# A change to a kernel

A Trainium2 kernel in raw Bass. Each change is traced through the code before it is run; then its result is given, and at the end why.

## The inputs

From the reference program:

~~~python
D_MODEL = 1024
BATCH = 1
SEQ = 512
DEPTH = 2
HEAD_DIM = 64
N_Q_HEADS = 8
N_KV_HEADS = 2
GQA_GROUP = N_Q_HEADS // N_KV_HEADS
WINDOW = 128
ROPE_THETA = 10000.0
RET_HEADS = 4
RET_QK_DIM = 128
RET_V_DIM = 2 * RET_QK_DIM
RET_CHUNK = 128
RET_THETA = 10000.0
D_FF = 4 * D_MODEL
EPS = 1e-6
ATT_Q = N_Q_HEADS * HEAD_DIM
ATT_KV = N_KV_HEADS * HEAD_DIM
RET_QK = RET_HEADS * RET_QK_DIM
RET_V = RET_HEADS * RET_V_DIM
SPLIT_SIZES = (ATT_Q, ATT_KV, ATT_KV, RET_QK, RET_QK, RET_V, RET_V, D_MODEL, D_MODEL)
W_IN = sum(SPLIT_SIZES)
SPLIT_POINTS = tuple(int(v) for v in np.cumsum(SPLIT_SIZES)[:-1])
CHUNK = 64
Q_BLOCK = 128
ATT_HEADS = 8
ATT_HEAD_DIM = 64
IDX_HEADS = 8
IDX_DIM = 64
TOPK_MAX = 256
ROPE_THETA_2 = 500000.0
ROPE_FRACTION_DIV = 4
GLA_HEADS = 4
GLA_DK = 128
GLA_DV = 256
GLA_GATE_RANK = 16
GLA_TAU = 16.0
D_FF_2 = 2816
CONV_WIDTH = 3
LN_EPS = 1e-5
DN_ALPHA = (2.0 * DEPTH) ** 0.25
DN_BETA = (8.0 * DEPTH) ** -0.25
IDXQ_WIDTH = IDX_HEADS * IDX_DIM
def setup_inputs(seed=0):
    out = dict(first_inputs(seed))
    for name, value in second_inputs(seed + 1).items():
        if name != "x":
            out[name + "_2"] = value
    return out
def setup_inputs(seed=0):
    import zlib
    import numpy as np
    out = dict(_drawn_inputs(seed))
    spreads = {}
    factors = {'sinks': 6.766,
     'gla_b_gate_2': 4.4,
     'gla_norm_g_2': 8.0,
     'b_mix_out_2': 2.699,
     'conv_b_2': 6.002}
    for name, (base, spread) in spreads.items():
        noise = np.random.default_rng([zlib.crc32(name.encode()), seed]).standard_normal(out[name].shape)
        drawn = base * np.exp(spread * noise) if base else spread * noise
        out[name] = __import__('jax').numpy.asarray(drawn.astype(out[name].dtype))
    for name, factor in factors.items():
        out[name] = (out[name] * factor).astype(out[name].dtype)
    return out
~~~

## The kernel

This version passes the check below. Parts that the changes do not touch are left out, as marked.

~~~python
from contextlib import ExitStack
import numpy as np
import concourse.bass as bass
from concourse import mybir
F32 = mybir.dt.float32
F32R = mybir.dt.float32r
I32 = mybir.dt.int32
ALU = mybir.AluOpType
ACT = mybir.ActivationFunctionType
AX = mybir.AxisListType.X
P = 128
D = 1024
S = 512
DEPTH = 2
KD = D // P
NB = S // P
# ... lines 17 to 20 left out
PANEL = 2048
HD = 64
WINDOW = 128
RET_HEADS, RET_QK, RET_V = 4, 128, 256
D_FF = 4 * D
FF1_GROUPS = 8
# ... lines 27 to 32 left out
NPA = 33 + 4 * FF1_GROUPS
NPB = 39 + 3 * FF2_GROUPS
NPANELS = DEPTH * (NPA + NPB)
CREDIT = 8
def _panel(rows):
    kt = rows.shape[0] // P
# ... lines 39 to 41 left out
def _stream(i):
    out = []
    for l in range(DEPTH):
        w = i["w_in"][l]
        q, k, v, rq, rk, rv, rg, ga, gb = np.split(w, [512, 640, 768, 1280, 1792, 2816, 3840, 4864], axis=1)
# ... lines 47 to 88 left out
VA = dict(g_mix=0, g_mlp=8, sinks=16)
VB = dict(gla_g=0, b_mix=8, ln1_g=16, ln1_b=24, ln2_g=32, ln2_b=40, conv_b=48, conv_w=92, g_final=224)
VW = 232
# ... lines 92 to 95 left out
        a[:, 0:8] = _tiles(i["g_mix"][l])
# ... lines 97 to 108 left out
CW = 1796
def _constants():
# ... lines 111 to 117 left out
    scale = RET_QK ** -0.5
# ... lines 119 to 132 left out
    rot = np.zeros((2, P, 2, S), f)
# ... lines 134 to 144 left out
SWAP_A = [r ^ 16 for r in range(32)]
SWAP_R = [r ^ 1 for r in range(32)]
SWAP_B = [(r + 8) % 16 if r < 16 else r for r in range(32)]
class Steps:
    def __init__(self, eng, name, sem, marks, sems):
        self.eng, self.name, self.sem, self.marks, self.sems = eng, name, sem, marks, sems
        self.n = 0
    def after(self, *names, own=True):
        need = {}
        for name in names:
            if name is None or (name not in self.marks and not self.marks.get("complete")):
                continue
            who, n = self.marks[name]
            need[who] = max(need.get(who, 0), n)
        if own:
            need[self.name] = self.n
        for who, n in need.items():
            if n > 0:
                self.eng.wait_ge(self.sems[who], n)
    def done(self, instruction, *name):
        instruction.then_inc(self.sem, 1)
        self.n += 1
        if name:
            self.marks[name if len(name) > 1 else name[0]] = (self.name, self.n)
def program(nc, stream, x_in, consts_in, rot_in, vec_in, wgate_in, pos_in, out, marks):
    ctx = ExitStack()
    with ctx:
        def sb(name, shape, dt=F32):
            return ctx.enter_context(nc.sbuf_tensor(name, shape, dt))
        def sem(name):
            return ctx.enter_context(nc.semaphore(name))
        X = sb("x", [P, KD, S])
        XH, XL = sb("x_hi", [P, KD, S], F32R), sb("x_lo", [P, KD, S], F32R)
# ... lines 178 to 181 left out
        RAW = sb("w_raw", [P, 2, PANEL])
# ... lines 183 to 188 left out
        TMP = sb("tmp", [P, 4, S])
        CT = sb("ct", [P, CW])
        ROT = sb("rotary", [P, 2, S])
        VEC = sb("vec", [P, 2, VW])
        ST = sb("stats", [P, 108])
        WG = sb("w_gate", [P, S])
        PS = ctx.enter_context(nc.psum_tensor("ps", [P, 8, S], F32))
        raw_full = [sem("raw_full0"), sem("raw_full1")]
# ... lines 197 to 207 stand in the diff
            return AR[:, a:a + n, :]
        G = unit(20, 8)
        SB = unit(0, 8)
        n_consts = [0]
        def const_dma(eng, dst, src, name):
            if n_consts[0]:
                eng.wait_ge(const_loaded, 16 * n_consts[0])
            eng.dma_start(dst, src).then_inc(const_loaded, 16)
            n_consts[0] += 1
            marks[name] = ("const", 16 * n_consts[0])
        def at_a(l):
            n = NPA * l
            return dict(q=n, kv=n + 1, rq=n + 3, rk=n + 5, ga=n + 7, rv0=n + 11, wa=n + 12, rv=n + 13, gb=n + 21, wb=n + 25,
                        wo=n + 29, ff=n + 33)
# ... lines 222 to 229 left out
            return PANEL // 2 if c == at_b(1)["misc"] else PANEL
        def high(c):
            return OWN_H[own_place[c]] if c in own_place else WH[:, c % 2, :]
        def low(c):
# ... lines 234 to 245 stand in the diff
                        .then_inc(raw_full[s], 16)
            for k in range(KD):
                sp.wait_ge(sems["act"], marks.get(("b", DEPTH - 1, "ln2_x", k), ("act", 1))[1])
                sp.dma_start(out.rearrange("(k p) s -> p k s", p=P)[:, k, :], X[:, k, :]).then_inc(stored, 16)
            sp.wait_ge(stored, 16 * KD)
        @block.gpsimd
        def _(pool):
            pool.sem_inc(lo_ready, 2)
            def low_half(first, i, j):
                c = first + j
                for o in range(0, columns_used(c), S):
                    if o % (2 * S) == 0:
                        pool.wait_ge(hi_ready, 4 * i + 2 * c + o // (2 * S) + 1)
# ... lines 259 to 265 stand in the diff
                        low_half(first, i, 0)
                        low_half(first, i, 1)
                for c in range(end - (end - first) % 2, min(end + 2, NPANELS)):
                    low_half(c, 0, 0)
                first = end + 2
        def bases(t, l):
            if t == "a":
                return 4 * FF1_GROUPS * l, 8 * FF1_GROUPS * l, 4 * FF1_GROUPS * l
            g1, g2 = FF1_GROUPS * DEPTH, FF2_GROUPS * l
            return 4 * (g1 + g2), 8 * (g1 + g2), 4 * g1 + 2 * g2
# ... lines 276 to 316 left out
        def over_step(t, i, per_pair):
            first = sum(step_sizes(t)[:i])
# ... lines 319 to 332 left out
        def run(work, n=1):
            for _ in range(n):
                next(work, None)
# ... lines 336 to 360 left out
        def _(pe):
            T = Steps(pe, "pe", sems["pe"], marks, sems)
# ... lines 363 to 378 left out
            def gemm_tiles(n, kt, ms, xh, xl, ready, name, halves=False, columns=slice(0, S)):
                pe.wait_ge(lo_ready, n + 3)
                for m in range(ms):
                    b = next_bank(name(m))
                    T.after(bank_reader[b], own=False)
                    for k in range(kt):
                        if m == 0:
                            T.after(ready(k), own=False)
                        if halves and k == kt // 2:
                            yield
                        c = (k * ms + m) * P
                        mm = split_products(PS[:, b, columns], k, k == kt - 1, high(n)[:, c:c + P], low(n)[:, c:c + P],
                                            xh[:, k, columns], xl[:, k, columns])
                    T.done(mm, *name(m))
                    bank_reader[b] = ("read",) + name(m)
                    if m == ms - 1:
                        marks[("panel", n)] = marks[name(m)]
                    yield
            def gemm(*args, columns=slice(0, S)):
                for _ in gemm_tiles(*args, columns=columns):
# ... lines 399 to 409 stand in the diff
                        high_products(PS[:, banks[m], columns], k, WH[:, s, c:c + P], WL[:, s, c:c + P], xh[:, k, columns])
                    T.after(ready(k), own=False)
                    for m in range(ms):
                        c = (k * ms + m) * P
                        mm = pe.matmul(PS[:, banks[m], columns], WH[:, s, c:c + P], xl[:, k, columns], start=False, stop=(k == kt - 1))
                        if k == kt - 1:
                            T.done(mm, *name(m))
                            bank_reader[banks[m]] = ("read",) + name(m)
                        elif read and m == ms - 1:
                            T.done(mm, *read(k))
                marks[("panel", n)] = marks[name(ms - 1)]
            def gemm_two(n, banks, ready, high_ready, name, columns):
                for p in range(2):
                    pe.wait_ge(lo_ready, n + p + 3)
# ... lines 424 to 442 left out
            def tok_tiles(n, ready, name, halves=False):
                s = n % 2
                pe.wait_ge(lo_ready, n + 3)
# ... lines 446 to 475 left out
            def token_sums(acc, bank, ready, name):
                T.after(ready, bank_reader[bank], own=False)
                for c in range(NB):
                    mm = pe.matmul(PS[:, bank, c:c + 1], acc[:, c * P:(c + 1) * P], CT[:, 128:129], start=True, stop=True)
                T.done(mm, *name)
# ... lines 481 to 512 left out
            def spread(bank, ready, name, column=104):
                T.after(ready, bank_reader[bank], own=False)
                for c in range(column, column + NB):
                    o = (c - column) * P
                    mm = pe.matmul(PS[:, bank, o:o + P], ST[:, c:c + 1].broadcast_to([P, P]), CT[:, 0:128],
                                   start=True, stop=True)
                T.done(mm, *name)
            def inverse_deviation(bank, t, l, which):
                T.after((t, l, which + "_acc", KD - 2), bank_reader[bank], own=False)
                token_columns(TMP[:, 2, :], bank, P, True, False)
                T.after((t, l, which + "_sq", KD - 1), own=False)
                T.done(token_columns(TMP[:, (KD - 1) % 2, :], bank, P, False), t, l, which + "_ms")
                bank_reader[bank] = (t, l, which + "_root")
                keep_clock(bank + 1, 1)
                spread(bank + 1, (t, l, which + "_inverse"), (t, l, which + "_spread"))
                bank_reader[bank + 1] = (t, l, which + "_scaled", KD - 1)
                keep_clock(bank, 2)
# ... lines 530 to 585 left out
            def mixer_gemms(l, w, t, gates):
# ... lines 587 to 590 left out
                for p in range(4):
                    if p:
                        gemm(w["wb"] + p, KD, 2, YH, YL, lambda k: (t, l, "r_lo", k), lambda m: (t, l, "wb", 2 * p + m))
                    else:
                        gemm_first(w["wb"], KD, 2, YH, YL, lambda k: (t, l, "r_lo", k), lambda m: (t, l, "wb", m),
                                   high_ready=lambda k: (t, l, "r_hi", k))
# ... lines 597 to 606 left out
            def ffn(l, t, ff, groups, kt, base_t, base_d, base_h, h_ready, behind_panel=None, behind_tile=None):
# ... lines 608 to 610 left out
                def first_up():
                    pe.wait_ge(up_read, base_t)
                    for p in range(2):
                        pe.wait_ge(lo_ready, ff + p + 3)
# ... lines 615 to 632 left out
                def up(g, s):
                    n = up_panel(ff, g, per)
                    slot = (up_panel(ff, s if isinstance(g, int) else s + 2, per)) % 2
                    for p in range(2):
                        pe.wait_ge(lo_ready, n + p + 3)
                        if isinstance(g, int) and g == 0 and p == 0:
                            if l or t == "b":
                                pe.wait_ge(up_read, base_t)
# ... lines 641 to 651 left out
                        for m in range(2):
# ... lines 653 to 655 left out
                            if not (isinstance(g, int) and g == 0 and l == 0):
                                pe.wait_ge(up_read, base_t + 4 * g + j - 3)
# ... lines 658 to 666 left out
                def down(g, s):
                    n = down_panel(ff, g, per, groups)
                    slot = down_panel(ff, s if isinstance(g, int) else s + 2, per, groups if isinstance(g, int) else 99) % 2
                    pe.wait_ge(hid_lo, base_h + kt * (g + 1))
                    ms = 16 // kt
                    for p in range(kt * 8 // 16):
                        pe.wait_ge(lo_ready, n + p + 3)
                        for m in range(ms):
                            d = p * ms + m
                            pe.wait_ge(down_added, CREDIT + base_d + 8 * g + d - 3)
# ... lines 677 to 683 left out
                def down_pair(g):
# ... lines 685 to 692 left out
                    pe.wait_ge(hid_lo, base_h + 2 * (g + 1))
                    pe.wait_ge(lo_ready, n + 3)
                    for d in range(4):
                        pe.wait_ge(down_added, CREDIT + base_d + 8 * g + d - 3)
                        part(d, 0)
                    pe.wait_ge(hid_lo, base_h + 2 * (g + 2))
                    pe.wait_ge(lo_ready, n + 4)
                    for d in range(4):
                        part(d, 1).then_inc(down_full, 2)
                    for d in range(4, 8):
                        pe.wait_ge(down_added, CREDIT + base_d + 8 * g + 2 * (d - 3))
# ... lines 704 to 724 left out
                        down(g, g)
                    elif g == groups - 2:
                        down_pair(g)
# ... lines 728 to 735 stand in the diff
                    marks[("panel", end - 2)] = ("down_full", done - 4)
                else:
                    for b in range(4, 8):
                        bank_reader[b] = (t, l, "ffn_out")
                    for k in range(KD):
                        marks[(t, l, "ffn_out", k)] = ("down_added", done - 2 * (KD - 1 - k))
                    marks[("panel", end - 1)] = ("up_full", base_t + 4 * groups)
                    marks[("panel", end - 2)] = ("up_full", base_t + 4 * groups - 2)
# ... lines 744 to 766 stand in the diff
                    for p in range(4):
                        yield from gemm_tiles(w["ga"] + p, KD, 2, XH, XL, h_ready, lambda m: (t, l, "ga", 2 * p + m), True)
                    yield from tok_tiles(w["rv0"], h_ready, lambda m: (t, l, "rv", 0, m), True)
                attention(pairs_a(l), l, t, fillers())
                for p in range(2):
                    if p:
                        gemm(w["wa"] + p, 4, 4, YH, YL, lambda k: (t, l, "ao_lo", k), lambda m: (t, l, "wa", 4 * p + m))
                    else:
                        gemm_first(w["wa"], 4, 4, YH, YL, lambda k: (t, l, "ao_lo", k), lambda m: (t, l, "wa", m),
                                   high_ready=lambda k: (t, l, "ao_hi", k))
# ... lines 777 to 834 left out
            for l in range(DEPTH):
                w, t = at_b(l), "b"
                T.after("consts_b", own=False)
                h_ready = lambda k: (t, l, "x_lo", k)
# ... lines 839 to 883 left out
                for p in range(2):
                    if p:
                        gemm(w["wa"] + p, 4, 4, YH, YL, lambda k: (t, l, "ao_lo", k), lambda m: (t, l, "wa", 4 * p + m))
                    else:
                        gemm_first(w["wa"], 4, 4, YH, YL, lambda k: (t, l, "ao_lo", k), lambda m: (t, l, "wa", m),
                                   high_ready=lambda k: (t, l, "ao_hi", k))
# ... lines 890 to 923 left out
                for h in range(GLA_HEADS):
# ... lines 925 to 929 left out
                    def kv(c):
# ... lines 931 to 969 left out
        def _(act):
            A = Steps(act, "act", sems["act"], marks, sems)
            def hi(c, k=0, i=0, used=None):
                if not k and c >= NPANELS:
                    return
                s = c % 2
                act.wait_ge(raw_full[s], 16 * (c // 2 + 1) + 8 * k * i)
                if used is not None:
                    act.wait_ge(*used)
                elif c >= 2 and c not in own_place:
                    act.wait_ge(*panel_used(c - 2))
                wh = WH[:, s, :] if k else high(c)
                for o in range(0, columns_used(c), 2 * S):
                    act.activation(wh[:, o:o + 2 * S], RAW[:, s, o:o + 2 * S], ACT.Copy)\
                       .then_inc(hi_ready, PANEL // columns_used(c))
# ... lines 985 to 987 left out
            def hi_own(t, l, c):
                rot = next_rot(l, t)
# ... lines 990 to 994 left out
            def split_hi(dst, src, after, name, own=True):
                A.after(*after, own=own)
                A.done(act.activation(dst, src, ACT.Copy), *name)
# ... lines 998 to 1002 left out
            def norm_squares(t, l, which, x_ready):
                return squares(lambda k: X[:, k, :], KD, lambda k: TMP[:, k % 2, :], x_ready,
                               lambda k: (t, l, which + "_acc", max(k - 2, 1)) if k >= 2 else None, (t, l, which + "_sq"))
# ... lines 1006 to 1009 left out
            def attention(pairs, l, t, fillers):
                steps = steps_of(pairs, t)
                last = len(steps) - 1
                def exponentials(i):
# ... lines 1014 to 1016 left out
                    for u in range(n):
                        for v in range(2):
# ... lines 1019 to 1022 left out
                            A.done(act.activation(e, e, ACT.Exp, bias=ST[:, h + 4:h + 5],
                                                  scale=-1.0, accum_out=ST[:, h + 8:h + 9]), t, l, "exp", i)
# ... lines 1025 to 1067 left out
            def mixer_gemms(l, w, t, gates, squared=iter(())):
                rot = next_rot(l, t)
# ... lines 1070 to 1095 left out
                for p in range(3):
                    hi(w["wo"] + p + 1)
                    if p and t == "a":
                        run(squared, 2)
                hi_own(t, l, w["ff"])
                if t == "b":
# ... lines 1102 to 1108 stand in the diff
                downs = per - 2
                def up_used(g, p):
                    return up_full, base_t + 4 * g + 2 * (p + 1)
                def down_used(g, p):
# ... lines 1113 to 1131 left out
                def up(gc, gi, i):
# ... lines 1133 to 1136 left out
                    for p in range(2):
# ... lines 1138 to 1144 left out
                        if kt == 2 and p == 1:
                            for m in range(2):
                                act.wait_ge(up_read, t0 + m + 1)
                                if not (gi == 0 and gc == 0):
                                    act.wait_ge(hid_ready, base_h + 2 * g + m - 1)
                                act.activation(AR[:, 4 + m, :], AR[:, m, :], ACT.Gelu_apprx_tanh).then_inc(gelu_done, 1)
                        for m in range(2):
                            j = 2 * p + m
                            if kt == 2:
                                act.wait_ge(up_full, t0 + j + 1)
                                if not (gi == 0 and gc == 0):
                                    if p == 0:
                                        act.wait_ge(gelu_done, base_c // 2 + 2 * g)
                                    else:
                                        act.wait_ge(hid_ready, base_h + 2 * g)
                                ch = 2 * g + m + (2 * FF2_GROUPS if p else 0)
                                tap, bias = VB["conv_w"] + 88 + ch, VB["conv_b"] + ch
                                act.activation(AR[:, j, :], PS[:, j, :], ACT.Identity, scale=VEC[:, l % 2, bass.ds(tap, 1)],
                                               bias=VEC[:, l % 2, bass.ds(bias, 1)]).then_inc(conv_begun, 1)
                                if final and j == 2:
                                    hi(down_panel(ff, gc, per, groups))
                            if kt == 4:
                                act.wait_ge(up_read, t0 + j + 1)
                                if not (gi == 0 and gc == 0 and base_h == 0):
                                    act.wait_ge(hid_lo, base_h + 4 * g + j - 3)
                                act.activation(AR[:, 4 + j, :], AR[:, j, :], ACT.Square).then_inc(hid_ready, 1)
                        if kt == 4:
                            for m in range(2):
                                j = 2 * p + m
                                act.wait_ge(hid_ready, base_h + 4 * g + j + 1)
                                if not (gi == 0 and gc < 2):
                                    act.wait_ge(down_full, CREDIT + base_d + 8 * (g - 1))
                                act.activation(YH[:, 4 * buf + j, :], AR[:, 4 + j, :], ACT.Copy).then_inc(hid_hi, 1)
                    if kt == 2:
                        act.wait_ge(hid_ready, base_h + 2 * g + 2)
                        if not (gi == 0 and gc == 0) and not final:
                            next_panel(gc - 1, gi, i)
                        for m in range(2):
                            if not (gi == 0 and gc < 2):
                                act.wait_ge(down_full, CREDIT + base_d + 8 * (g - 1))
                            act.activation(YH[:, 2 * buf + m, :], AR[:, 6 + m, :], ACT.Copy).then_inc(hid_hi, 1)
# ... lines 1186 to 1190 left out
                def next_panel(gc, gi, i):
                    last = gi == 0 and gc == groups - 1
                    nxt_up = not (gi == 0 and gc >= groups - 2)
                    if nxt_up:
                        hi_up(gc + 2, gi, i, 0)
# ... lines 1196 to 1201 stand in the diff
                A.after()
                up(0, 0, 0)
                trips = (groups - (2 if kt == 2 else 1)) // 2
# ... lines 1205 to 1216 left out
                    down(g, 0, 0)
            def warm_root():
                A.after("eps")
# ... lines 1220 to 1235 stand in the diff
                    if to_x and k == 4:
                        hi(second_panel + 1, used=panel_used(second_panel - 3))
# ... lines 1238 to 1264 stand in the diff
                        read((t, l, "rqk", 2 * p + m), AR[:, 6 + 2 * p + m, :])
                        yield
                def filler_reads():
# ... lines 1268 to 1279 left out
                for _ in retention_reads(0):
                    pass
                if l == 0:
                    const_dma(act, VEC[:, 1, :], vec_in[1], "vec1")
                A.after((t, l, "roped", 3))
# ... lines 1285 to 1290 stand in the diff
                        read((t, l, "rv", h, m), values_a(h)[:, m, :], ACT.Copy, (t, l, "ao_lo", 3),
                             (t, l, "r_out", h - 2, 1) if h >= 2 else None)
                        yield
# ... lines 1294 to 1329 left out
                squared = norm_squares(t, l, "n2", lambda k: ("read", t, l, "wo", k))
                mixer_gemms(l, w, t, gates, squared)
                def stream_hi(k):
                    A.after(("read", t, l, "wo", k), (t, l, "merged_read", k))
                    g = VA["g_mlp"] + k
                    A.done(act.activation(XH[:, k, :], X[:, k, :], ACT.Copy, scale=VEC[:, l % 2, g:g + 1]), t, l, "h2_hi", k)
# ... lines 1336 to 1338 left out
                for k in range(6, KD):
                    stream_hi(k)
                for _ in squared:
                    pass
                warm_root()
# ... lines 1344 to 1352 stand in the diff
            for l in range(DEPTH):
                w, t = at_b(l), "b"
                const_dma(act, WG[:, :], wgate_in[l], ("w_gate", l))
# ... lines 1356 to 1532 left out
        def _(dve):
            V = Steps(dve, "dve", sems["dve"], marks, sems)
# ... lines 1535 to 1537 left out
            def lo(dst, src, high, after, name, own=True):
                V.after(*after, own=own)
                V.done(dve.tensor_tensor(dst, src, high.bitcast(F32), ALU.subtract), *name)
            def rope(x, swap, name, after, part=TMP[:, 2, :], columns=slice(0, S)):
                V.after(*after)
                V.done(dve.stream_shuffle(part, x, swap))
                V.after()
                V.done(dve.tensor_tensor(part, part, ROT[:, 1, columns], ALU.mult))
                V.after()
                V.done(dve.tensor_tensor(x, x, ROT[:, 0, columns], ALU.mult))
                V.after()
                V.done(dve.tensor_tensor(x, x, part, ALU.add), *name)
            def inverse_root(after):
# ... lines 1551 to 1557 stand in the diff
                    yield
            def square_sums(t, l, which):
                return sums(lambda k: TMP[:, k % 2, :], lambda k: (t, l, which + "_sq", k), (t, l, which + "_acc"))
            def shift(t, l, which, k):
# ... lines 1562 to 1564 left out
            def layer_tile(t, l, which, m):
# ... lines 1566 to 1570 left out
                for k in added.get(m, ()):
                    V.after((t, l, which + "_sq", k - 1), (t, l, which + "_sq", k))
                    V.done(dve.tensor_tensor(TMP[:, 1, :], square_of(which, 0) if k == 1 else TMP[:, 1, :],
                                             square_of(which, k), ALU.add), t, l, which + "_sq_sum")
# ... lines 1575 to 1580 stand in the diff
                spread_bank = 7 if which == "n2" else 5
                def dst(k):
                    return X[:, k, :] if to_x else TMP[:, k % 2, :]
                def hi_name(k):
                    return ("b", 0, "x_hi", k) if to_x else (t, l, h + "_hi", k)
                def lo_name(k):
                    return ("b", 0, "x_lo", k) if to_x else (t, l, h + "_lo", k)
                gains = VEC[:, 1 if to_x else l % 2, gain:gain + KD]
                for k in range(KD + 1):
                    if k < KD:
                        V.after(*[hi_name(k - 2), lo_name(k - 2)] if k >= 2 else [(t, l, which + "_spread")], own=False)
                        V.done(dve.scalar_tensor_tensor(dst(k), X[:, k, :], gains[:, k:k + 1], PS[:, spread_bank, :],
                                                        ALU.mult, ALU.mult), t, l, which + "_scaled", k)
                    if k:
                        j = k - 1
                        lo(XL[:, j, :], dst(j), XH[:, j, :], [hi_name(j)], lo_name(j), own=False)
            def attention(pairs, l, t, beside):
# ... lines 1598 to 1616 left out
                def normalise(i):
# ... lines 1618 to 1620 left out
                    sums = ST[:, c + 8:c + 8 + 2 * n]
# ... lines 1622 to 1675 left out
            def mixer_gemms(l, t):
                rot = next_rot(l, t)
# ... lines 1678 to 1694 left out
                adding = square_sums(t, l, "n2") if t == "a" else iter(())
# ... lines 1696 to 1713 left out
            def ffn(l, t, groups, kt, base_t, base_d, base_h, adding):
# ... lines 1715 to 1720 left out
                def up(gc, gi, i):
                    g = gc + gi * i
                    buf = gc % 2
                    first = gi == 0 and gc == 0
                    for p in range(2):
                        if kt == 2:
                            for m in range(2):
                                j = 2 * p + m
                                ch = 2 * g + m + (2 * FF2_GROUPS if p else 0)
                                for tap in (1, 2):
# ... lines 1731 to 1736 left out
                                    ins = dve.scalar_tensor_tensor(AR[:, j, tap:S], PS[:, j, 0:n], wv, AR[:, j, tap:S],
                                                                   ALU.mult, ALU.add)
                                    ins.then_inc(tap_added if tap == 1 else up_read, 1)
                        if kt == 4:
                            for m in range(2):
                                j = 2 * p + m
                                dve.wait_ge(up_full, base_t + 4 * g + j + 1)
                                if first and j == 0:
                                    V.after((t, l, "n2_spread_read"))
                                if not (first and base_h == 0):
                                    dve.wait_ge(hid_ready, base_h + 4 * g + j - 3)
                                dve.scalar_tensor_tensor(AR[:, j, :], PS[:, j, :], 0.0, TMP[:, 2, :], ALU.max, ALU.mult)\
                                   .then_inc(up_read, 1)
                            for m in range(2):
                                j = 2 * p + m
                                dve.wait_ge(hid_hi, base_h + 4 * g + j + 1)
                                dve.tensor_tensor(YL[:, 4 * buf + j, :], AR[:, 4 + j, :], YH[:, 4 * buf + j, :].bitcast(F32),
                                                  ALU.subtract).then_inc(hid_lo, 1)
                    if kt == 2:
                        for m in range(2):
                            dve.wait_ge(gelu_done, base_c // 2 + 2 * g + m + 1)
                            dve.wait_ge(up_read, base_t + 4 * g + 3 + m)
                            if not first:
                                dve.wait_ge(hid_lo, base_h + 2 * g + m - 1)
# ... lines 1761 to 1765 left out
                def hidden_lo(gc, gi, i, m):
                    g, k = gc + gi * i, 2 * (gc % 2) + m
                    dve.wait_ge(hid_hi, base_h + 2 * g + m + 1)
                    dve.tensor_tensor(YL[:, k, :], AR[:, 6 + m, :], YH[:, k, :].bitcast(F32), ALU.subtract).then_inc(hid_lo, 1)
                def down(gc, gi, i):
                    g = gc + gi * i
                    for m in range(8):
                        dve.wait_ge(down_full, CREDIT + base_d + 8 * g + m + 1)
                        dve.wait_ge(down_added, CREDIT + base_d + 8 * g + m - 7)
                        dve.tensor_tensor(X[:, m, :], X[:, m, :], PS[:, 4 + m % 4, :], ALU.add).then_inc(down_added, 1)
# ... lines 1776 to 1780 left out
                def down_pair(g):
                    for m in range(8):
                        dve.wait_ge(down_full, CREDIT + base_d + 8 * g + 2 * m + 2)
                        dve.wait_ge(down_added, CREDIT + base_d + 8 * g + m - 7)
                        dve.tensor_tensor(X[:, m, :], X[:, m, :], PS[:, 4 + m % 4, :], ALU.add).then_inc(down_added, 2)
                        dve.wait_ge(down_added, CREDIT + base_d + 8 * g + 2 * m + 2)
# ... lines 1787 to 1798 left out
                        down(g, 0, 0)
                    elif g == groups - 2:
                        down_pair(g)
# ... lines 1802 to 1820 stand in the diff
                             YSCR[:, KD + 7, :])
                        yield
                attention(pairs_a(l), l, t, retention_ropes())
# ... lines 1824 to 1828 left out
                for h in range(RET_HEADS + 1):
# ... lines 1830 to 1848 left out
                    if h < RET_HEADS:
# ... lines 1850 to 1853 left out
                        for c in (1, 2):
                            ps = PS[:, 6, 256:512] if c == 1 else PS[:, 7, 0:256]
                            V.after()
                            V.done(dve.scalar_tensor_tensor(flat[:, 256 * c:256 * c + 256], flat[:, 256 * c - 256:256 * c],
                                                            g_chunk, ps, ALU.mult, ALU.add), t, l, "state", h, c + 1)
                    if h:
                        for e in range(2):
                            i = 2 * (h - 1) + e
# ... lines 1862 to 1868 stand in the diff
                V.after("vec2" if l == 0 else "vec3")
                def rope_b(j):
                    c = columns_b(j)
                    rope(AR[:, j, c], SWAP_B, (t, l, "roped", j), [("read", t, l, "q", j), (t, l, "rot_tables")],
# ... lines 1873 to 2028 left out
def kernel(**inputs):
# ... lines 2030 to 2032 left out
    consts, rot = _constants()
# ... lines 2034 to 2042 left out
    def build(marks):
        nc = bacc.Bacc("TRN2", target_bir_lowering=False, num_devices=1)
        args = [nc.dram_tensor(n, a.shape, mybir.dt.from_np(a.dtype), kind="ExternalInput").ap() for n, a in arrays.items()]
        args.append(nc.dram_tensor("y_t", (D, S), F32, kind="ExternalOutput").ap())
        program(nc, *args, marks)
        return nc
    marks = {}
# ... lines 2050 to 2054 left out
~~~

## The check

Each version is built for the chip and then run in the instruction-level simulator with its race detector on. The run must end, and the outputs must be finite and agree with the reference within bounds. A version can fail by a data race, a semaphore race, a deadlock, NaN or inf, wrong values, a read of memory that it has not written, or a refusal by the build. The simulator fills memory that was never written with NaN and refuses most reads of bytes that still belong to an earlier tile.

## Change 1, to the kernel above

~~~diff
--- before.py
+++ after.py
@@ -197,11 +197,13 @@
         hi_ready, lo_ready = sem("hi_ready"), sem("lo_ready")
         const_loaded, stored = sem("const_loaded"), sem("stored")
         x_loaded = [sem("x_loaded%d" % c) for c in range(4)]
+        first_low, first_vec = sem("first_low"), sem("first_vec")
         up_full, down_full, down_added = sem("up_full"), sem("down_full"), sem("down_added")
         sems = dict(pe=sem("pe_done"), act=sem("act_done"), dve=sem("dve_done"), const=const_loaded,
                     up_full=up_full, down_full=down_full, down_added=down_added, x0=x_loaded[0], x1=x_loaded[1], x2=x_loaded[2],
-                    x3=x_loaded[3])
+                    x3=x_loaded[3], first_vec=first_vec, up_read=None)
         up_read, hid_ready, hid_hi, hid_lo = sem("up_read"), sem("hid_ready"), sem("hid_hi"), sem("hid_lo")
+        sems["up_read"] = up_read
         conv_begun, tap_added, gelu_done = sem("conv_begun"), sem("tap_added"), sem("gelu_done")
         block = ctx.enter_context(nc.Block())
         def unit(a, n=1):
@@ -234,12 +236,14 @@
             return OWN_L[own_place[c]] if c in own_place else WL[:, c % 2, :]
         @block.sync
         def _(sp):
+            sp.dma_start(RAW[:, 0, :], stream[0:1, :, :].rearrange("o p n -> p (o n)")).then_inc(raw_full[0], 16)
             for c in range(4):
                 k = slice(2 * c, 2 * c + 2)
                 sp.dma_start(X[:, k, :], x_in.rearrange("(k p) s -> p k s", p=P)[:, k, :]).then_inc(x_loaded[c], 16)
                 marks[("x_in", c)] = ("x%d" % c, 16)
             sp.wait_ge(x_loaded[2], 16)
-            with sp.Fori(0, NPANELS // 2) as i:
+            sp.dma_start(RAW[:, 1, :], stream[1:2, :, :].rearrange("o p n -> p (o n)")).then_inc(raw_full[1], 16)
+            with sp.Fori(1, NPANELS // 2) as i:
                 for s in range(2):
                     sp.wait_ge(lo_ready, 2 * i + s + 1)
                     sp.dma_start(RAW[:, s, :], stream[bass.ds(2 * i + s, 1), :, :].rearrange("o p n -> p (o n)"))\
@@ -259,7 +263,14 @@
                     ins = nc.gpsimd.tensor_tensor(low(c)[:, o:o + S], RAW[:, c % 2, o:o + S], high(c)[:, o:o + S].bitcast(F32),
                                                   ALU.subtract)
                 ins.then_inc(lo_ready, 1)
-            first = 0
+            for q in range(4):
+                pool.wait_ge(hi_ready, q // 2 + 1)
+                o = q * S
+                ins = nc.gpsimd.tensor_tensor(low(0)[:, o:o + S], RAW[:, 0, o:o + S], high(0)[:, o:o + S].bitcast(F32),
+                                              ALU.subtract)
+                ins.then_inc(first_low if q < 3 else lo_ready, 1)
+            low_half(1, 0, 0)
+            first = 2
             for end in sorted(c for c, p in own_place.items() if p == 0) + [NPANELS]:
                 if end > first:
                     with pool.Fori(0, (end - first) // 2) as i:
@@ -399,11 +410,17 @@
                     pass
             def gemm_first(n, kt, ms, xh, xl, ready, name, read=None, high_ready=None, columns=slice(0, S)):
                 s = n % 2
-                pe.wait_ge(lo_ready, n + 3)
+                if n:
+                    pe.wait_ge(lo_ready, n + 3)
                 banks = [next_bank(name(m)) for m in range(ms)]
                 for b in banks:
                     T.after(bank_reader[b], own=False)
                 for k in range(kt):
+                    if n == 0 and k % 2 == 0:
+                        if k < 6:
+                            pe.wait_ge(first_low, k // 2 + 1)
+                        else:
+                            pe.wait_ge(lo_ready, 3)
                     T.after((high_ready or ready)(k), own=False)
                     for m in range(ms):
                         c = (k * ms + m) * P
@@ -728,8 +745,9 @@
                 done = CREDIT + base_d + 8 * groups
                 end = ff + per * groups
                 if kt == 4:
+                    marks[(t, l, "up_out")] = ("up_read", base_t + 4 * groups)
                     for b in range(8):
-                        bank_reader[b] = (t, l, "ffn_out")
+                        bank_reader[b] = (t, l, "up_out" if b < 4 else "ffn_out")
                     for k in range(KD):
                         marks[(t, l, "ffn_out", k)] = ("down_added", done - KD + 1 + k)
                     marks[("panel", end - 1)] = ("down_full", done)
@@ -744,23 +762,30 @@
                 marks[(t, l, "ffn_out")] = ("down_added", done)
             for l in range(DEPTH):
                 w, t = at_a(l), "a"
+                h_ready = lambda k: (t, l, "h_lo", k)
+                u_ready = lambda k: (t, l, "u_lo", k)
+                gemm_first(w["q"], KD, 2, XH, XL, u_ready, lambda m: (t, l, "q", m), high_ready=lambda k: (t, l, "u_hi", k))
                 if l == 0:
                     T.after("ident_ones", own=False)
-                inverse_deviation(4, t, l, "n1")
-                h_ready = lambda k: (t, l, "h_lo", k)
-                gemm_first(w["q"], KD, 2, XH, XL, h_ready, lambda m: (t, l, "q", m), high_ready=lambda k: (t, l, "h_hi", k))
-                gemm(w["kv"], KD, 2, XH, XL, h_ready, lambda m: (t, l, "q", 4 + m))
-                T.after("consts_a", own=False)
-                gemm(w["q"] + 2, KD, 2, XH, XL, h_ready, lambda m: (t, l, "q", 2 + m))
+                token_sums(TMP[:, 2, :], 4, (t, l, "n1_acc", KD - 1), (t, l, "n1_ms"))
+                bank_reader[4] = (t, l, "n1_root")
+                keys = gemm_tiles(w["kv"], KD, 2, XH, XL, u_ready, lambda m: (t, l, "q", 4 + m))
+                run(keys)
+                spread(5, (t, l, "n1_inverse"), (t, l, "n1_spread"))
+                bank_reader[5] = (t, l, "n1_scaled", KD - 1)
+                for _ in keys:
+                    pass
+                gemm_first(w["q"] + 2, KD, 2, XH, XL, u_ready, lambda m: (t, l, "q", 2 + m), lambda k: (t, l, "u_read", k))
+                marks[(t, l, "u_read", KD - 1)] = marks[(t, l, "q", 3)]
                 T.after(("read", t, l, "q", 5), bank_reader[6], own=False)
                 for n in range(NB):
                     mm = pe.transpose(PS[:, 6, n * P:(n + 1) * P], AR[:, 18, n * P:(n + 1) * P], CT[:, 0:128])
                 T.done(mm, t, l, "v_tok")
                 def retention_tiles(p, halves=False):
                     return gemm_tiles(w["rq"] + p, KD, 2, XH, XL, h_ready, lambda m: (t, l, "rqk", 2 * p + m), halves)
-                for _ in retention_tiles(0):
-                    pass
+                gemm_first(w["rq"], KD, 2, XH, XL, h_ready, lambda m: (t, l, "rqk", m), high_ready=lambda k: (t, l, "h_hi", k))
                 bank_reader[6] = (t, l, "v_read")
+                T.after("consts_a", own=False)
                 def fillers():
                     for p in range(1, 4):
                         yield from retention_tiles(p, True)
@@ -1102,7 +1127,7 @@
                     warm_root()
                 run(squared, 2 if t == "a" else 5)
                 hi_own(t, l, w["ff"] + 1)
-            def ffn(l, t, ff, groups, kt, base_t, base_d, base_h):
+            def ffn(l, t, ff, groups, kt, base_t, base_d, base_h, beside=iter(())):
                 per = 2 + (2 if kt == 4 else 1)
                 base_c = base_d - 8 * FF1_GROUPS * DEPTH if kt == 2 else 0
                 base_c = base_c // 2
@@ -1196,6 +1221,7 @@
                     elif not last:
                         hi_down(groups - 1, 0, 0, 0)
                     else:
+                        run(beside, 5)
                         hi(ff + per * groups)
                         if ff + per * groups in own_place:
                             hi(ff + per * groups + 1)
@@ -1220,16 +1246,12 @@
                 A.done(act.activation(ST[:, 98:99], ST[:, 96:97], ACT.Sqrt))
             def token_root(bank, ready, name):
                 A.after(ready)
-                sums = PS[:, bank, 0:NB] if name[2] == "n2_root" else PS[:, bank, 0:S:P]
+                sums = PS[:, bank, 0:S:P] if name[0] == "f" else PS[:, bank, 0:NB]
                 A.done(act.activation(ST[:, 100:104], sums, ACT.Sqrt, scale=1.0 / D, bias=ST[:, 96:97]), *name)
             def norm(t, l, which, squared, bank, second_panel, to_x=False):
                 for _ in squared:
                     pass
-                if (t, l, which) == ("a", 0, "n1"):
-                    const_dma(act, CT[:, 256:CW], consts_in[0, :, 256:CW], "consts_a")
                 warm_root()
-                if (t, l, which) == ("a", 0, "n1"):
-                    hi(0)
                 token_root(bank, (t, l, which + "_ms"), (t, l, which + "_root"))
                 hi(second_panel, used=panel_used(second_panel - 4) if to_x else None)
                 for k in range(KD):
@@ -1238,27 +1260,58 @@
                     src = X[:, k, :] if to_x else TMP[:, k % 2, :]
                     hn = ("b", 0, "x_hi", k) if to_x else (t, l, ("h_hi" if which == "n1" else "h2_hi"), k)
                     split_hi(XH[:, k, :], src, [(t, l, which + "_scaled", k)], hn, own=False)
+            def entry(l):
+                t = "a"
+                x_ready = lambda k: ("x_in", k // 2) if l == 0 else (t, l - 1, "ffn_out", k)
+                squared = norm_squares(t, l, "n1", x_ready)
+                def stream_hi(k):
+                    A.after(x_ready(k), "vec%d" % l)
+                    g = VA["g_mix"] + k
+                    A.done(act.activation(XH[:, k, :], X[:, k, :], ACT.Copy, scale=VEC[:, l % 2, g:g + 1]), t, l, "u_hi", k)
+                for k in range(KD):
+                    if l == 0 and k in (4, 6):
+                        run(squared, 2)
+                        yield
+                    stream_hi(k)
+                    yield
+                    if l and k < 6:
+                        run(squared)
+                        yield
+                hi(at_a(l)["kv"])
+                yield
+                for _ in squared:
+                    pass
+            act.dma_start(VEC[:, 0, :], vec_in[0]).then_inc(first_vec, 16)
+            marks["vec0"] = ("first_vec", 16)
             const_dma(act, CT[:, 0:256], consts_in[0, :, 0:256], "ident_ones")
-            const_dma(act, VEC[:, 0, :], vec_in[0], "vec0")
+            A.after("eps")
+            A.done(act.activation(ST[:, 99:100], ST[:, 96:97], ACT.Square))
+            hi(0)
+            entries = [entry(l) for l in range(DEPTH)]
             for l in range(DEPTH):
                 w, t = at_a(l), "a"
-                if l:
-                    A.after((t, l - 1, "roped", 12))
+                for _ in entries[l]:
+                    pass
+                if l == 0:
+                    const_dma(act, CT[:, 256:CW], consts_in[0, :, 256:CW], "consts_a")
                     const_dma(act, ROT[:, :, :], rot_in[0], ("rot", l, 0))
-                norm(t, l, "n1", norm_squares(t, l, "n1", lambda k: ("x_in", k // 2) if l == 0 else (t, l - 1, "ffn_out", k)), 4,
-                     w["q"] + 1)
-                if l == 0:
-                    const_dma(act, ROT[:, :, :], rot_in[0], ("rot", l, 0))
+                warm_root()
                 for m in range(2):
                     read((t, l, "q", m), AR[:, m, :])
+                token_root(4, (t, l, "n1_ms"), (t, l, "n1_root"))
                 hi(w["kv"] + 1)
                 read((t, l, "q", 4), AR[:, 4, :])
                 read((t, l, "q", 5), AR[:, 18, :])
                 hi(w["q"] + 3)
+                for k in range(KD):
+                    split_hi(XH[:, k, :], TMP[:, k % 2, :], [(t, l, "n1_scaled", k), (t, l, "u_read", k)], (t, l, "h_hi", k),
+                             own=False)
                 for m in range(2, 4):
                     read((t, l, "q", m), AR[:, m, :])
-                A.after((t, l, "v_tok"))
-                A.done(act.activation(AR[:, 5, :], PS[:, 6, :], ACT.Copy), t, l, "v_read")
+                for n in range(NB):
+                    A.after((t, l, "v_tok"), (t, l, "n1_inverse"))
+                    c = slice(n * P, (n + 1) * P)
+                    A.done(act.activation(AR[:, 5, c], PS[:, 6, c], ACT.Copy, scale=ST[:, 104 + n:105 + n]), t, l, "v_read")
                 def retention_reads(p):
                     hi(w["rq"] + p + 1)
                     for m in range(2):
@@ -1285,6 +1338,9 @@
                 const_dma(act, ROT[:, :, :], rot_in[1], ("rot", l, 1))
                 attention(pairs_a(l), l, t, filler_reads())
                 hi(w["wa"] + 1)
+                if l + 1 < DEPTH:
+                    A.after((t, l, "roped", 12))
+                    const_dma(act, ROT[:, :, :], rot_in[0], ("rot", l + 1, 0))
                 def rv_reads(h):
                     hi(w["rv"] + 2 * h + 1)
                     for m in range(2):
@@ -1344,9 +1400,10 @@
                 token_root(6, (t, l, "n2_ms"), (t, l, "n2_root"))
                 A.after((t, l, "n2_spread"))
                 A.done(act.activation(TMP[:, 2, :], PS[:, 7, :], ACT.Copy), t, l, "n2_spread_read")
-                ffn(l, t, w["ff"], FF1_GROUPS, 4, *bases(t, l))
                 if l == 0:
+                    A.after((t, l, "h2_lo", KD - 1))
                     const_dma(act, VEC[:, 0, :], vec_in[2], "vec2")
+                ffn(l, t, w["ff"], FF1_GROUPS, 4, *bases(t, l), entries[l + 1] if l + 1 < DEPTH else iter(()))
             norm("f", 0, "n1", norm_squares("f", 0, "n1", lambda k: ("a", DEPTH - 1, "ffn_out", k)), 4,
                  at_b(0)["misc"], to_x=True)
             const_dma(act, VEC[:, 1, :], vec_in[3], "vec3")
@@ -1551,7 +1608,7 @@
                 V.after(*after)
                 V.done(dve.reciprocal(TMP[:, 3, :], TMP[:, 3, :]))
             def sums(src, ready, name):
-                for k in range(1, KD if name[2] == "n2_acc" else KD - 1):
+                for k in range(1, KD - 1 if name[0] == "f" else KD):
                     a = src(0) if k == 1 else TMP[:, 2, :]
                     V.after(ready(0) if k == 1 else None, ready(k))
                     V.done(dve.tensor_tensor(TMP[:, 2, :], a, src(k), ALU.add), *name, k)
@@ -1575,6 +1632,28 @@
             def token_inverse(t, l, which):
                 V.after((t, l, which + "_root"))
                 V.done(dve.reciprocal(ST[:, 104:108], ST[:, 100:104]), t, l, which + "_inverse")
+            def entry(l):
+                t = "a"
+                adding = square_sums(t, l, "n1")
+                for k in range(KD):
+                    g = VA["g_mix"] + k
+                    V.after((t, l, "u_hi", k), "vec%d" % l, own=False)
+                    V.done(dve.scalar_tensor_tensor(XL[:, k, :], X[:, k, :], VEC[:, l % 2, g:g + 1],
+                                                    XH[:, k, :].bitcast(F32), ALU.mult, ALU.subtract), t, l, "u_lo", k)
+                    if k and l:
+                        run(adding)
+                    yield
+                for _ in adding:
+                    pass
+            def scale_again(t, l, gain):
+                for k in range(KD + 1):
+                    if k < KD:
+                        V.after(*[(t, l, "h_hi", k - 2), (t, l, "h_lo", k - 2)] if k >= 2 else [], own=False)
+                        V.done(dve.scalar_tensor_tensor(TMP[:, k % 2, :], X[:, k, :], VEC[:, l % 2, gain + k:gain + k + 1],
+                                                        PS[:, 5, :], ALU.mult, ALU.mult), t, l, "n1_scaled", k)
+                    if k:
+                        j = k - 1
+                        lo(XL[:, j, :], TMP[:, j % 2, :], XH[:, j, :], [(t, l, "h_hi", j)], (t, l, "h_lo", j), own=False)
             def norm(t, l, which, gain, to_x=False):
                 token_inverse(t, l, which)
                 h = "h" if which == "n1" else "h2"
@@ -1802,19 +1881,25 @@
                 dve.wait_ge(down_added, CREDIT + base_d + 8 * groups)
                 for _ in adding:
                     pass
+            entries = [entry(l) for l in range(DEPTH)]
             for l in range(DEPTH):
                 t = "a"
                 for b in range(4):
                     marks[(t, l, "mask", b)] = marks.get("consts_a", ("const", 16))
-                if l == 0:
-                    run(square_sums(t, l, "n1"), KD)
-                V.after("vec%d" % l)
-                norm(t, l, "n1", VA["g_mix"])
+                for _ in entries[l]:
+                    pass
                 o = VA["sinks"]
                 V.after((t, l - 1, "negmax") if l else None)
                 V.done(dve.tensor_scalar(ST[:, 16:24], VEC[:, l % 2, o:o + 8], -1.0, None, ALU.mult))
-                for j in (0, 1, 4, 2, 3):
-                    rope(AR[:, j, :], SWAP_A, (t, l, "roped", j), [("read", t, l, "q", j), ("rot", l, 0)])
+                token_inverse(t, l, "n1")
+                for e in range(2):
+                    V.after((t, l, "n1_spread"), ("rot", l, 0))
+                    V.done(dve.tensor_tensor(ROT[:, e, :], ROT[:, e, :], PS[:, 5, :], ALU.mult))
+                for j in (0, 1, 4):
+                    rope(AR[:, j, :], SWAP_A, (t, l, "roped", j), [("read", t, l, "q", j)])
+                scale_again(t, l, VA["g_mix"])
+                for j in (2, 3):
+                    rope(AR[:, j, :], SWAP_A, (t, l, "roped", j), [("read", t, l, "q", j)])
                 def retention_ropes():
                     for j in range(8):
                         rope(AR[:, 6 + j, :], SWAP_R, (t, l, "roped", 5 + j), [("read", t, l, "rqk", j), ("rot", l, 1)],
@@ -1862,7 +1947,7 @@
                             lo(YL[:, i, :], AR[:, 18 + e, :], YH[:, i, :], [(t, l, "r_hi", i)], (t, l, "r_lo", i))
                 mixer_gemms(l, t)
                 token_inverse(t, l, "n2")
-                ffn(l, t, FF1_GROUPS, 4, *bases(t, l), square_sums(*(("a", l + 1) if l + 1 < DEPTH else ("f", 0)), "n1"))
+                ffn(l, t, FF1_GROUPS, 4, *bases(t, l), entries[l + 1] if l + 1 < DEPTH else square_sums("f", 0, "n1"))
             norm("f", 0, "n1", VB["g_final"], to_x=True)
             for l in range(DEPTH):
                 t = "b"
~~~

### Trace

1. Hunks in order.
 - Semaphores: adds `first_low`, `first_vec`, and `sems["up_read"]`.
 - SP: loads panels 0 and 1 outside the loop; `Fori` starts at 1.
 - Pool: does panel 0 in four pieces and panel 1 by `low_half(1, 0, 0)`; `first = 2`.
 - PE `gemm_first`: waits per piece when `n == 0`.
 - PE ffn: banks 0-3 are released by `up_out`.
 - PE layer a: q, k and v are multiplied from an unnormalised `u`; `token_sums` uses bank 4 and `spread` bank 5; `rq` uses `gemm_first`.
 - ACT: ffn takes `beside`; `token_root` picks its columns by `name[0]`; adds an `entry` generator; moves the rotary and `vec2` loads.
 - DVE: `sums` length, `entry`, `scale_again`, rotary scaled by bank 5, new `adding` for ffn.

2. Panel stream. Is the count kept? `hi(0)` runs two activations of 1024 columns, so `hi_ready` reaches 1 and then 2. Pool's `pool.wait_ge(hi_ready, q // 2 + 1)` needs 1, 1, 2, 2. Pieces 0 to 2 raise `first_low` to 3; the fourth lifts `lo_ready` from 2 to 3. `low_half(1, 0, 0)` waits for `hi_ready` 3 and 4. SP at i=1, s=0 waits for `lo_ready` 3, which is panel 0 finished; at s=1 it waits for 4. `raw_full[0]` is 16, as `hi(0)` needs. The parity of `end - first` is unchanged by taking 2 off, so the own-panel tail is the same.

3. PE on panel 0. Column `(k * 2 + m) * 128` for k=0,1 lies in 0..511, piece 0; k=2,3 is piece 1; k=4,5 piece 2; k=6,7 piece 3. The waits `first_low` 1, 2, 3 and `lo_ready` 3 match. `read` is given for panel q+2, and k=7 gets its `u_read` mark from `(t, l, "q", 3)`, so the name exists for all k.

4. Constants. `vec0` has its own semaphore and maps to `("first_vec", 16)`, which `sems` holds. `vec2` overwrites `VEC[:, 0]` only after `h2_lo` 7 and after ACT's own readings. The kt=4 ffn readings printed take nothing from `VEC`. `up_read=None` is replaced before any `Steps` is made.

5. ACT `entry(0)`, run by hand. The loop has `if l == 0 and k in (4, 6): run(squared, 2)` before `stream_hi(k)`. The order is therefore u_hi 0, 1, 2, 3; then squares 0 and 1; then u_hi 4, 5; then squares 2 and 3; then u_hi 6, 7; then `hi(kv)`; then squares 4 to 7. The body of `squares` is left out. Its arguments in `norm_squares` are printed: destination `TMP[:, k % 2, :]`, and for k >= 2 the name `(t, l, which + "_acc", max(k - 2, 1))`. Square 2 overwrites `TMP[:, 0, :]`, so it must follow acc 1, which reads squares 0 and 1.

6. Who produces `("a", 0, "n1_acc", 1)`? Only DVE's `sums`, through `adding = square_sums(t, l, "n1")` in `entry`. There the line is `if k and l: run(adding)`. For l=0 it is false at every k. `adding` is drained only by `for _ in adding: pass` after the loop, so DVE's order is u_lo 0 to 7 and then acc 1 to 7.

7. Does u_lo 6 need ACT's later work? `V.after((t, l, "u_hi", k), "vec%d" % l, own=False)` makes it wait for u_hi 6. ACT issues u_hi 6 after squares 2 and 3. ACT holds at square 2 for acc 1; DVE holds at u_lo 6 for u_hi 6; acc 1 stands behind u_lo 7. ScalarE and VectorE queues are strict FIFO by the Trainium skill's PSUM page, so neither gets past its wait.

8. Could another path release the cycle? The DVE main loop at l=0 runs `for _ in entries[l]: pass` and nothing else first; no printed line advances layer 0's sums before that. In the first pass `after` skips unknown names, but once `marks` is complete the wait is real. If `squares` yielded ahead of its instruction instead of after it, the two `run(squared, 2)` calls would give square 0, then squares 1 and 2. Square 2 would still come before u_hi 6. A `squares` without the acc wait would instead overwrite `TMP[:, 0, :]` ahead of its reader. Nothing printed breaks the cycle.

9. Layer 1 for comparison. ACT alternates u_hi k and square k up to k=5, then u_hi 6, 7, then squares 6, 7. DVE alternates u_lo k and acc k. Acc 6 needs square 6, which follows u_hi 7 and so the add of tile 7. Where ffn calls `run(adding)` is left out. The passing order had acc k needing tile k, so at most six calls come before the seventh add, which are steps 0 to 5 here; step 6 falls after it. `run(beside, 5)` covers u_hi 0, square 0, u_hi 1, square 1, u_hi 2, none of which waits on a sum. This layer would be sound.

10. Remaining places. `sums` now stops short only for `"f"`, agreeing with `token_sums` for layer a and with `inverse_deviation(..., KD - 2)` for the final norm. Whether second-stack code uses `sums` or `token_root` is left out. The rotary reload for layer 1 waits for `roped` 12. Scaling q and k by the rotary table and v by `ST[:, 104 + n]` replaces the normalisation, since the gain is already in `u`. `ROT` times bank 5 has one PSUM input, which is legal for VectorE.

11. Weighing. Nothing printed fails at build time or races before ACT reaches square 2 of layer 0. The cycle there holds on every schedule: ACT waits for acc 1, DVE for u_hi 6, and PE for the later u tiles. The forecast is a deadlock at the start of the first layer.

Verdict before the run: it deadlocks (chance of passing: 5 in 100).

### Result

The version deadlocked.

~~~text
DeadlockException: Deadlock detected!
simulate(): machine quiescent with 33 timeline(s) still parked — deadlock:
  core 0 I-113: parked on SemWait { wait: SyncWait { sync_type: semaphore, id: 102, ant_name: Some("hi_ready"), wait_mode: sem_ge_imm, wait_value: Some(3), wait_reg: None }, receive_overhead_ns: 35 }
  core 0 I-15794: parked on SemWait { wait: SyncWait { sync_type: semaphore, id: 117, ant_name: Some("dve_done"), wait_mode: sem_ge_imm, wait_value: Some(11), wait_reg: None }, receive_overhead_ns: 4 }
  core 0 I-20456: parked on SemWait { wait: SyncWait { sync_type: semaphore, id: 116, ant_name: Some("act_done"), wait_mode: sem_ge_imm, wait_value: Some(12), wait_reg: None }, receive_overhead_ns: 11 }
  core 0 I-26018: parked on SemWait { wait: SyncWait { sync_type: semaphore, id: 103, ant_name: Some("lo_ready"), wait_mode: sem_ge_reg, wait_value: None, wait_reg: Some("SP_tmp_74") }, receive_overhead_ns: 0 }
  core 0 I-525: parked on SemWait { wait: SyncWait { sync_type: semaphore, id: 116, ant_name: Some("act_done"), wait_mode: sem_ge_imm, wait_value: Some(12), wait_reg: None }, receive_overhead_ns: 29 }
[cut]
~~~

## Trying a fix

Steps 5 to 7 found it: ACT, parked on `dve_done` 11 at square 2, wants acc 1; DVE and PE, parked on `act_done` 12, want u_hi 6. `hi_ready` 3 follows. `if k and l` must let layer 0 sum before u_lo 6.

~~~diff
--- before.py
+++ after.py
@@ -1641,5 +1641,5 @@
                     V.done(dve.scalar_tensor_tensor(XL[:, k, :], X[:, k, :], VEC[:, l % 2, g:g + 1],
                                                     XH[:, k, :].bitcast(F32), ALU.mult, ALU.subtract), t, l, "u_lo", k)
-                    if k and l:
+                    if k and (l or k > 4):
                         run(adding)
                     yield
~~~

Acc 1 now follows u_lo 5 and needs only squares 0 and 1, so ACT reaches u_hi 6. Acc 2 and acc 3, after u_lo 6 and 7, need squares 2 and 3, already issued before u_hi 6. Layer 1 keeps its order and the total stays seven sums. The remaining risk is a later fault that the early deadlock hid, in bank choice or the layer 1 handover, parts of which are left out. Chance of passing: 70 in 100.

The patched version passed the check.

The run confirms the cause and ends with correct outputs; the patched version was not run on a chip. It cures the fault: `n1_acc` 1 now precedes `u_lo` 6. Putting `n1_acc` 2 before `u_lo` 7 is slightly more order than the cycle required. The cause's "must" is too strong: ACT's `k in (4, 6)` could be mended instead. Its match of `dve_done` 11 to square 2 rests on left-out DVE marks and is only likely.

## Why change 1 failed

The deciding rule is the code's own waits together with in-order issue: by the Trainium skill's PSUM page the ScalarE and VectorE queues are strict FIFO, so a wait at the head holds everything behind it. Before the change, DVE ran `run(square_sums(t, l, "n1"), KD)` with no `u_lo` ahead of the sums, and ACT split no tile before its squares. A chip would hang too (not run).

The trace in hindsight. The trace's forecast was right, by the real cause. Steps 5 to 7 decided it.

Step 9 has one miscount: "at most six calls come before the seventh add" should say the eighth, since tile 7 is the eighth of tiles 0 to 7. Its bound of six calls does not follow from the waits either: before the change `sums` for `n1` ended at acc 6, and a further call through `next(work, None)` would have waited for nothing. Its finding on layer 1 also leans on the left-out place where `ffn` calls `run(adding)`; the patched version, which keeps those lines and passes, settles that doubt.

Steps 5 and 8 rested on the left-out body of `squares`. The awaited `act_done` 12 agrees with the order assumed there. The patched version also closes the doubt in step 10 about second-stack users of `sums` and `token_root`.

To carry over. When a change interleaves two streams on one in-order engine, write out the issue orders of the engines that wait on each other for each branch (here l = 0 against later layers), and check that no wait needs an instruction another engine issues only after waiting, itself or through a third engine, for something further down this queue.
